# A change to a kernel

A Trainium2 kernel in Tile. Each change is traced through the code before it is run; then its result is given, and at the end why.

## The inputs

From the reference program:

~~~python
D_MODEL = 1024
BATCH = 1
SEQ = 1024
DEPTH = 2
DEC_BATCH = 1
DEC_SEQ = 32
PAST_LEN = 128
CHUNK = 64
N_META = 16
Q_BLOCK = 128
SCAN_BLOCK = 64
EPS = 1e-6
L2_EPS = 1e-6
GROUP_W = D_MODEL // 4
MIX_W = 4 * GROUP_W
A_HEADS = 4
A_NOPE = 64
A_ROPE = 32
A_V = GROUP_W // A_HEADS
A_QRANK = 192
A_KVRANK = 128
A_SCALE = (A_NOPE + A_ROPE) ** -0.5
ROPE_BASE = 10000.0
B_HEADS = 4
B_HD = GROUP_W // B_HEADS
B_W_LORA = 64
B_A_LORA = 64
B_G_LORA = 128
B_GN_EPS = 64e-5
C_HEADS = 4
C_P = GROUP_W // C_HEADS
C_GROUPS = 2
C_N = 64
C_CONV = 4
C_CONV_CH = GROUP_W + 2 * C_GROUPS * C_N
D_HEADS = 4
D_DK = GROUP_W // D_HEADS
D_DV = GROUP_W // D_HEADS
D_CONV = 4
D_CONV_CH = 3 * GROUP_W
D_FF = 2816
FFN_CONV = 3
A_COLS = A_QRANK + A_KVRANK + A_ROPE
B_COLS = 3 * GROUP_W + B_W_LORA + B_A_LORA + B_G_LORA
C_COLS = GROUP_W + C_CONV_CH + C_HEADS
D_COLS = D_CONV_CH + GROUP_W + 2 * D_HEADS
IN_COLS = A_COLS + B_COLS + C_COLS + D_COLS
_first_inputs = setup_inputs
~~~

The reference program's inputs, by name, type and shape:

~~~text
x_prompt: float32 [1, 1024, 1024]
x_sample: float32 [1, 32, 1024]
cache_mla_ckv: float32 [2, 1, 128, 128]
cache_mla_krope: float32 [2, 1, 128, 32]
state_rwkv: float32 [2, 1, 4, 64, 64]
state_rwkv_shift: float32 [2, 1, 1024]
state_ssd: float32 [2, 1, 4, 64, 64]
state_ssd_conv: float32 [2, 1, 3, 512]
state_gdn: float32 [2, 1, 4, 64, 64]
state_gdn_conv: float32 [2, 1, 3, 768]
state_ffn_conv: float32 [2, 1, 2, 5632]
meta_tokens: float32 [16, 1024]
norm1_g: float32 [2, 1024]
w_in: float32 [2, 1024, 3180]
a_gq: float32 [2, 192]
a_wuq: float32 [2, 192, 384]
a_gkv: float32 [2, 128]
a_wuk: float32 [2, 128, 256]
a_wuv: float32 [2, 128, 256]
a_gout: float32 [2, 256]
b_mu: float32 [2, 1024]
b_w0: float32 [2, 256]
b_w2: float32 [2, 64, 256]
b_a0: float32 [2, 256]
b_a2: float32 [2, 64, 256]
b_g2: float32 [2, 128, 256]
b_kk: float32 [2, 256]
b_ka: float32 [2, 256]
b_rk: float32 [2, 4, 64]
b_gnw: float32 [2, 256]
b_gnb: float32 [2, 256]
c_convw: float32 [2, 4, 512]
c_convb: float32 [2, 512]
c_dtb: float32 [2, 4]
c_alog: float32 [2, 4]
c_d: float32 [2, 4]
c_gnorm: float32 [2, 256]
d_convw: float32 [2, 4, 768]
d_alog: float32 [2, 4]
d_dtb: float32 [2, 4]
d_gnorm: float32 [2, 64]
w_out: float32 [2, 1024, 1024]
norm2_g: float32 [2, 1024]
f_wup: float32 [2, 1024, 5632]
f_convw: float32 [2, 3, 5632]
f_wdown: float32 [2, 2816, 1024]
final_g: float32 [1024]
~~~

## The kernel

This version passes the check below. Parts that the changes do not touch are left out, as marked.

~~~python
import math
import numpy as np
import concourse.bass as bass
import concourse.tile as tile
from concourse import mybir
F32 = mybir.dt.float32
F32R = mybir.dt.float32r
AF = mybir.ActivationFunctionType
ALU = mybir.AluOpType
AX = mybir.AxisListType
PSUM = bass.MemoryType.PSUM
DRAM = bass.MemoryType.DRAM
# ... lines 13 to 23 left out
TH = HS + NPR
XBLK = [(0, 308), (308, 384), (692, 384)]
HBLK = [(0, 320), (320, 384), (704, 384)]
NBLK = 3
BATCH = [(0, 0, 3), (0, 3, 2), (1, 5, 3), (1, 8, 3), (2, 11, 3), (2, 14, 3)]
NSLOT = 17
DFF = 2816
NFF = 22
FG = [(2 * i, 2) for i in range(NFF // 2)]
NF = 5
TI = 800
RB = 0.4
RC = 3.0
RA = 1.0
# ... lines 38 to 43 stand in the diff
KH = 4
EPS = 1e-6
A_SCALE = 96 ** -0.5
DEC = math.exp(-0.5)
BIG = 2.0 ** 62
NEG = -1e30
SIDES = ("right", "left")
B_ORDER = [f"b{i}" for i in (6, 7, 0, 1, 2, 3, 4, 5)]
FIRST = B_ORDER[:NF]
_A, _B, _C, _D = 0, 352, 1376, 2148
CPERM = [64 * (2 * g + a) + d for a in range(2) for g in range(2) for d in range(64)]
def _win_cols():
    r = lambda a, n: list(range(a, a + n))
# ... lines 57 to 74 left out
WIN_IDX = {n: i for i, n in enumerate(WIN_ORDER)}
# ... lines 76 to 78 left out
for _n, _k in (("g1", 8), ("g2", 8), ("mu", 8), ("w0", 2), ("a0", 2), ("kk", 2), ("ka", 2), ("rk", 2), ("gnw", 2),
# ... lines 80 to 93 left out
for _n, _k in (("ones", 128), ("cst", 8), ("ident", 128), ("blk", 128), ("mb", 256), ("mk", 256), ("mm", 128), ("sneg", 64),
# ... lines 95 to 98 left out
def _consts():
    c = np.zeros((P, NC0), np.float32)
    def put(n, a):
        o, k = _C0[n]
        a = np.asarray(a, np.float32).reshape(a.shape[0], -1)
        assert a.shape[1] == k, (n, a.shape, k)
        c[:a.shape[0], o:o + k] = a
    put("ident", np.eye(128))
# ... lines 107 to 144 left out
    cs = np.zeros((128, 8))
    cs[:] = [1.0, EPS, 64e-5, math.log(0.125), 0, 0, 0, 0]
    put("cst", cs)
    return c
def _rope_tables():
    half = 16
    inv = np.power(np.float32(10000.0), -np.arange(half, dtype=np.float32) / np.float32(half)).astype(np.float32)
    pos = np.zeros(TH, np.float32)
    pos[:NS] = 128 + np.arange(NS)
    pos[HS:] = np.arange(NPR) - NM
    ang = (pos[None, :] * inv[:, None]).astype(np.float32)
    cos, sin = np.cos(ang), np.sin(ang)
    c32 = np.concatenate([cos, cos], 0)
    s32 = np.concatenate([-sin, sin], 0)
    return np.stack([np.tile(c32, (4, 1)), np.tile(s32, (4, 1))], 1).astype(np.float32)
MPB = dict(u=11, U=5, v=2, i=4, w=9, w1=2, w2=1, w4=1, w5=1, xc=2, a0=1, ld=1, k=4, st=3)
MPD = dict(u=14, U=4, v=3, i=5, w=4, w1=2, w2=1, w4=1, w5=1, xc=2, ld=1, k=4, st=3)
# ... lines 162 to 168 stand in the diff
class Net:
    def __init__(self, nc, tc, io):
# ... lines 171 to 176 stand in the diff
        return f"{s}_{self.n}"
    def cc(self, n, lo=0, k=None, p0=0, p1=P):
        o, kk = _C0[n]
        k = kk - lo if k is None else k
        return self.const[p0:p1, o + lo:o + lo + k]
    def vec(self, n, i, p0=0, p1=P):
        o, k = _V[n]
        return self.vecs[p0:p1, o + i:o + i + 1]
    def vecr(self, n):
        o, k = _V[n]
        return self.vecs[:, o:o + k]
    def wv(self, n, i, p0=0, p1=P):
        o, k = _W[n]
        return self.drv[p0:p1, o + i:o + i + 1]
    def wvr(self, n):
        o, k = _W[n]
        return self.drv[:, o:o + k]
    def one(self, p0=0, p1=P):
        return self.cc("cst", 0, 1, p0, p1)
# ... lines 196 to 202 stand in the diff
        self.nc.vector.tensor_tensor(out, a, b, op=ALU.mult)
    def stt(self, out, a, s, b, op0, op1):
        self.nc.vector.scalar_tensor_tensor(out, a, s, b, op0=op0, op1=op1)
    def ts(self, out, a, s1, s2=None, op0=ALU.mult, op1=None):
        if s2 is None:
            self.nc.vector.tensor_scalar(out, a, s1, None, op0=op0)
        else:
            self.nc.vector.tensor_scalar(out, a, s1, s2, op0=op0, op1=op1)
    def cp(self, out, in_):
        self.nc.vector.tensor_copy(out, in_)
    def acp(self, out, in_):
        self.nc.scalar.copy(out, in_)
    def dma(self, out, in_):
        self.nc.sync.dma_start(out=out, in_=in_)
    def rsqrt(self, out, in_, scale, eps, tmp):
        p0, p1 = 0, out.shape[0]
        self.act(tmp, in_, AF.Ln, scale=scale, bias=self.cc("cst", eps, 1, p0, p1))
        self.act(out, tmp, AF.Exp, scale=-0.5)
    def sigmoid_from_exp(self, out, e):
        self.ts(e, e, BIG, 1.0, ALU.min, ALU.add)
# ... lines 223 to 230 left out
    def load_w(self, src, n=1024, act_hi=True, pool=None):
# ... lines 232 to 238 left out
        self.dma(raw[:, :n] if len(src.shape) == 2 else raw.rearrange("p (m c) -> p m c", m=src.shape[1]), src)
        self.split(hi[:, :n], lo[:, :n], raw[:, :n], act_hi)
        return hi, lo
    def dense(self, ps, w, xs, c0, n, off=0, first=True, last=True):
        hi, lo = w
        nk = len(xs)
        for k, (xh, xl) in enumerate(xs):
            a, b = off + k * P, off + (k + 1) * P
            self.mm(ps, hi[:, a:b], xh[:, c0:c0 + n], start=first and k == 0, stop=False)
# ... lines 248 to 251 left out
    def mean_sq(self, xt, n, late=False):
        t = lambda tag: self.sp.tile([P, 384], F32, tag=tag, name=self.nm(tag))
        ps = self.pp.tile([P, 512], F32, tag="g", name=self.nm("nps"))
        accs = [t("na") for _ in range(2)]
        if late:
            for k in range(KD):
                sq = t("nt")
                self.act(sq[:, :n], xt[k], AF.Square)
                self.mm(ps[:, :n], self.cc("ones"), sq[:, :n], k == 0, k == KD - 1)
        else:
            for e in range(2):
                acc = accs[e]
                self.act(acc[:, :n], xt[4 * e], AF.Square)
                for k in range(4 * e + 1, 4 * e + 4):
                    sq = t("nt")
                    self.act(sq[:, :n], xt[k], AF.Square)
                    (self.nc.vector, self.nc.gpsimd)[e].tensor_tensor(acc[:, :n], acc[:, :n], sq[:, :n], op=ALU.add)
            self.tt(accs[0][:, :n], accs[0][:, :n], accs[1][:, :n], ALU.add)
            self.mm(ps[:, :n], self.cc("ones"), accs[0][:, :n])
# ... lines 271 to 273 left out
    def norm(self, xt, b, hs):
        n = XBLK[b][1]
        r = self.mean_sq(xt, n)
        for k in range(KD):
            t = self.sp.tile([P, 384], F32, tag="nt", name=self.nm("nt"))
            self.stt(t[:, :n], xt[k], self.vec("g1", k), r[:, :n], ALU.mult, ALU.mult)
# ... lines 280 to 288 left out
    def norm2(self, xt, b):
        n = XBLK[b][1]
        r = self.mean_sq(xt, n, b == 2)
        def scale(k):
            t = xt[k] if b else self.sp.tile([P, 384], F32, tag="nt", name=self.nm("nt"))[:, :n]
            self.stt(t, xt[k], self.vec("g2", k), r[:, :n], ALU.mult, ALU.mult)
# ... lines 295 to 302 left out
    def w_in_tile(self, l, nme, hs, done, pool=None):
        with self.tc.high_priority(HPO):
            w = self.load_w(self.io["win"][l, WIN_IDX[nme]], pool=pool)
        def block(b):
# ... lines 307 to 309 left out
            with self.tc.high_priority(HPO):
                done(nme, b, n, ps)
        return block
    def raw_tile(self, nme, b, n, ps, hist, h):
# ... lines 314 to 319 left out
        self.acp(rt[:, 3:3 + n], ps[:, :n])
# ... lines 321 to 327 left out
    def done_b(self, nme, b, n, ps):
# ... lines 329 to 332 left out
        self.stt(o[:, :n], rt[:, 2:2 + n], self.vec("mu", i), o[:, :n], ALU.mult, ALU.add)
# ... lines 334 to 342 left out
    def done_conv(self, nme, b, n, ps, i, hist, cw, bias, ocv, dst):
# ... lines 344 to 350 left out
        for w in (2, 1, 0):
            self.stt(t[:, :n], rt[:, w:w + n], self.vec(cw, 4 * i + w), t[:, :n], ALU.mult, ALU.add)
# ... lines 353 to 376 left out
    def done_a(self, nme, b, n, ps):
# ... lines 378 to 381 left out
        self.acp(t[0:r, :n], ps[0:r, :n])
        if i == 2:
            self.cp(self.sm[96:108, c0:c0 + n], ps[96:108, :n])
            self.smalls(b)
        self.dma(self.ain[b][0:r, i, :n], t[0:r, :n])
    def smalls(self, b):
# ... lines 388 to 399 left out
        self.stt(sp, q(tmp, 0), 0.0, sp, ALU.max, ALU.add)
        self.ts(q(tmp, 2), sp, self.wv("nal", 0, 0, 12))
        for bi, (blk, s0, ns) in enumerate(BATCH):
            if blk == b:
                w = 64 * ns
                cs = slice(64 * s0 - c0, 64 * s0 - c0 + w)
                self.nc.vector.tensor_tensor_scan(cum[:, cs], self.cc("scan", 0 if bi == 0 else 64, w, 64, 76),
                                                  q(tmp, 2)[:, cs], 0.0, op0=ALU.mult, op1=ALU.add)
# ... lines 408 to 410 left out
        for src, sel, c, k in ((self.sm[64:76], (64, 76), 0, 4), (self.sm[0:12], (0, 12), 4, 2)):
            ps = self.pp.tile([P, 512], F32, tag="e", name=self.nm("colp"))
            pv = ps[:, :ns * k].rearrange("p (s c) -> p s c", c=k)
            for half in range(2):
                for s in range(ns):
                    self.mm(pv[64 * half:64 * half + 64, s], src[:, 64 * (s0 + s):64 * (s0 + s) + 64],
                            self.cc("selc", 6 * half + c, k, *sel))
            self.cp(self.cols[:, s0:s0 + ns, c:c + k], pv)
    def attn_setup(self, l):
        t = lambda tag, shape, a: a.tile(shape, F32, tag=tag, name=self.nm(tag))
        q = self.aq
        self.wukv = t("wukv", [P, 512], q)
        self.dma(self.wukv, self.io["wukv"][l])
        cckv = t("cckv", [P, 128], q)
        self.dma(cckv, self.io["cckv"][l])
        ckr = t("ckr", [P, 128], q)
        self.dma(ckr[64:96], self.io["ckr"][l])
        self.wuq0 = t("wuq0", [P, 512], q)
        self.wuq1 = t("wuq1", [P, 512], q)
        self.dma(self.wuq0, self.io["wuq"][l, 0:128])
        self.dma(self.wuq1[0:64], self.io["wuq"][l, 128:192])
# ... lines 432 to 437 left out
        self.cp(self.K[64:96, :, NPR:NPR + 128], ckr[64:96].unsqueeze(1).to_broadcast([32, 4, 128]))
        self.k_nope(cckv, 0, 128, NPR)
        self.v_tile(cckv[:, 0:128], 9)
    def k_nope(self, src, s0, n, dst):
        for p in range(2):
            ps = self.pp.tile([P, 512], F32, tag="g", name=self.nm("kps"))
            self.mm(ps[:, :n], self.wukv[:, 128 * p:128 * p + 128], src[:, s0:s0 + n])
            self.acp(self.K[0:64, 2 * p, dst:dst + n], ps[0:64, :n])
            self.acp(self.K[0:64, 2 * p + 1, dst:dst + n], ps[64:128, :n])
    def v_tile(self, src, i, n=P):
        ps = self.pp.tile([P, 512], F32, tag="g", name=self.nm("vps"))
        self.mm(ps[0:n, :256], src, self.wukv[:, 256:512])
        self.acp(self.V[0:n, i].rearrange("p r (b d) -> p r b d", b=3)[:, :, 0:3:2, :],
                 ps[0:n, :256].rearrange("p (r b d) -> p r b d", r=2, b=2))
    def attn_prep(self, l, b):
        c0, n = HBLK[b]
        t = lambda tag, shape=(P, 384): self.aq.tile(list(shape), F32, tag=tag, name=self.nm(tag))
# ... lines 455 to 460 left out
        self.dma(rope[:, :, :n], self.io["rope"][:, :, c0:c0 + n])
# ... lines 462 to 464 left out
        ps = pg()
        self.mm(ps[:, :n], self.cc("ones"), sq[:, :n])
        r = t("at")
        self.rsqrt(r[:, :n], ps[:, :n], 1.0 / 128, 1, sq[:, :n])
        self.stt(cn[:, :n], cn[:, :n], self.vec("gkv", 0), r[:, :n], ALU.mult, ALU.mult)
        self.dma(self.io["o_ckv"][l][:, c0:c0 + n], cn[:, :n])
        ps = pg()
        self.mm(ps[64:96, :n], self.cc("perm", 0, 32, 64, 96), mix[64:96, :n])
# ... lines 473 to 476 left out
        self.tt(kr[64:96, :n], kr[64:96, :n], kr2[64:96, :n], ALU.add)
        self.dma(self.io["o_kr"][l][:, c0:c0 + n], kr[64:96, :n])
        yield
        for a0, a1, dst in [(0, NS, NPR + 128), (HS, n, 0)] if b == 0 else [(0, n, c0 - HS)]:
            m = a1 - a0
            self.nc.gpsimd.tensor_copy(self.K[64:96, :, dst:dst + m],
                                       kr[64:96, a0:a1].unsqueeze(1).to_broadcast([32, 4, m]))
            self.k_nope(cn, a0, m, dst)
        if b == 0:
            self.v_tile(cn[:, 0:NS], 10, NS)
            ps = pg()
            for h in range(4):
                H, v = slice(32 * h, 32 * h + 32), slice(64 * h, 64 * h + 64)
                self.mm(ps[H, :256], cn[:, NS:64], self.wukv[:, 256:512])
                self.acp(self.V[H, 0, 0, 64 * (h % 2):64 * (h % 2) + 64], ps[H, v])
# ... lines 492 to 498 left out
        self.tt(sq0[0:64, :n], sq0[0:64, :n], sq1[0:64, :n], ALU.add)
        ps = pg()
        self.mm(ps[:, :n], self.cc("ones"), sq0[:, :n])
# ... lines 502 to 525 left out
    def attn_score(self, Q, h, c, nq, nk, s, pm, banks):
        nc = self.nc
        W = self.aq.tile([P, 1040], F32, tag="W", name=self.nm("W"))
# ... lines 529 to 548 left out
        M = nmx[0:nq, 0:1]
        if npc > 1:
            M = nmx[0:nq, 3:4]
            nc.vector.tensor_reduce(M, nmx[0:nq, 0:npc], axis=AX.X, op=ALU.min)
        for ps, k0, k1 in pcs:
# ... lines 554 to 557 left out
        self.nc.tensor.matmul(out, a, self.cc("ident"), start=True, stop=True, is_transpose=True)
    def attn_turn(self, srcs, nq, tag):
        ps = self.pp.tile([P, 512], F32, tag=tag, name=self.nm("trp"))
# ... lines 561 to 566 left out
    def attn_out(self, l, b):
# ... lines 568 to 576 left out
        st = None
        for u in units + [None]:
            new = None
            if u is not None:
                s, c, nq, nk, h = u
                if h == 0:
                    pm = self.aq.tile([P, 4, 32], F32, tag="pm", name=self.nm("pm"))
                    self.nc.gpsimd.memset(pm, 0.0)
                    O = self.pp.tile([P, 512], F32, tag="c", name=self.nm("O"))
                    st = pm, O
# ... lines 587 to 593 left out
        w, r = (self.aq.tile([P, 1040], F32, tag="W", name=self.nm("W")) for _ in range(2))
        sq = w[:, 0:768].rearrange("p (a n) -> p a n", a=2)
        self.act(sq[:, :, :n], oc[:, :, :n], AF.Square)
        ps = self.pp.tile([P, 512], F32, tag="h", name=self.nm("aps"))
# ... lines 598 to 604 left out
    def attn_value(self, s, c, nq, nk, h, pm, O, W, banks, oc):
# ... lines 606 to 609 left out
        for i in range(0, len(src), 4):
            part = src[i:i + 4]
# ... lines 612 to 615 left out
        ps = self.pp.tile([P, 512], F32, tag="h", name=self.nm("trp"))
# ... lines 617 to 627 left out
        for hh in range(2):
            D, S = slice(64 * hh, 64 * hh + 64), slice(64 - 64 * hh, 128 - 64 * hh)
            self.act(r[D, :, :nq], O4[S, hh, :, :nq], AF.Ln)
        self.act(r[:, :, :nq], r[:, :, :nq], AF.Exp, scale=-1.0)
        for hh in range(2):
            D = slice(64 * hh, 64 * hh + 64)
# ... lines 634 to 642 left out
    def u(self, s, shape=(P, 384)):
        return self.mp.tile(list(shape), F32, tag="u", name=self.nm(s))
# ... lines 645 to 647 left out
        return self.mp.tile(list(shape), F32, tag="U", name=self.nm(s))
    def w(self, s, shape):
        return self.mp.tile(list(shape), F32, tag="w", name=self.nm(s))
# ... lines 651 to 654 left out
    def st(self, s):
        return self.mp.tile([P, 2, 64], F32, tag="st", name=self.nm(s))
    def w2(self, s):
        return self.mp.tile([P, 256], F32, tag="w2", name=self.nm(s))
    def ps(self, tag, s="mps"):
        t = self.pm[tag]
        if len(t) > 1:
            self.pk = 1 - self.pk
            t = t[self.pk]
        return self.pp.tile([P, 512], F32, tag=t, name=self.nm(s))
    def head_sums(self, x, W, tag="g"):
        ps = self.ps(tag)
# ... lines 667 to 670 left out
    def tok(self, src, n, s):
        ps = self.ps("g", s)
# ... lines 673 to 679 left out
    def inv_base(self, LM, n):
# ... lines 681 to 683 left out
        L = LM.rearrange("p a s t d -> p (a s) t d")[:, :, 0, :]
# ... lines 685 to 692 left out
        D = self.dp.tile([q, P, 16], F32, tag=f"ivd{self.pm['t']}{n}", name=self.nm("ivd"), bufs=4)
# ... lines 694 to 696 left out
        X, XT = XX[:, 0], XX[:, 1]
# ... lines 698 to 722 left out
    def inv_levels(self, LM, xc, n):
        q = 2 * n
        L = LM.rearrange("p a s t d -> p (a s) t d")[:, :, 0, :]
# ... lines 726 to 733 left out
        X, XT = full
        H = [slice(0, 64), slice(64, 128)]
# ... lines 736 to 738 left out
        bank = lambda s: self.ps("i", s)[:, :64 * q].rearrange("p (q d) -> p q d", d=64)
        N = v(self.iv("ivn"))
        self.mul(N, L, self.cc("m16").unsqueeze(1).to_broadcast([P, q, 64]))
        ps = bank("ivP")
# ... lines 743 to 748 left out
        ps = bank("ivQ")
# ... lines 750 to 755 left out
        ps = bank("ivR")
# ... lines 757 to 762 left out
        ps = bank("ivP")
# ... lines 764 to 769 left out
        ps = bank("ivR")
# ... lines 771 to 780 left out
        self.R = self.st("R")
        self.dma(self.R, self.io["s_rwkv"][l])
    def b_front(self, l, bi):
        nc = self.nc
        blk, s0, n = BATCH[bi]
        W = 64 * n
        c0 = 64 * s0
        off = c0 - HBLK[blk][0]
        first = bi == 0
        X = self.mp.tile([P, 8, 192], F32, tag="ld", name=self.nm("bx"))
# ... lines 791 to 794 left out
        g4 = lambda t: t[:, :2 * W].rearrange("p (a s t) -> p a s t", a=2, s=n)
# ... lines 796 to 803 left out
        for p in range(2):
            cs = slice(128 * p, 128 * p + 128)
# ... lines 806 to 809 left out
        for p in range(2):
            cs = slice(128 * p, 128 * p + 128)
# ... lines 812 to 822 left out
        for c_ in (0, W):
            nc.vector.tensor_tensor_scan(cum[:, c_:c_ + W], self.cc("scan", 0 if first else 64, W), sw[:, c_:c_ + W],
                                         0.0, op0=ALU.mult, op1=ALU.add)
# ... lines 826 to 828 left out
        if first:
            m = 4
            h5 = c4[:, :, 0, :].rearrange("p a (e t) -> p a e t", e=2)
            self.cp(inn[:, :, 0:2], h5[:, :, :, 15])
            self.cp(inn[:, :, 2:4], c4[:, :, 1:3, 31])
            self.tt(h5, h5, inn[:, :, 0:2].unsqueeze(3).to_broadcast([P, 2, 2, 32]), ALU.subtract)
            self.tt(c4[:, :, 1:3], c4[:, :, 1:3], inn[:, :, 2:4].unsqueeze(3).to_broadcast([P, 2, 2, 64]), ALU.subtract)
        else:
            m = n
            self.cp(inn[:, :, 0:n], c4[:, :, :, 31])
# ... lines 839 to 842 left out
        if first:
            self.cp(end[:, :, 0:2], g4(E1)[:, :, 0, 31:64:32])
            self.cp(end[:, :, 2:4], g4(E1)[:, :, 1:3, 63])
        else:
            self.cp(end[:, :, 0:n], g4(E1)[:, :, :, 63])
# ... lines 848 to 853 left out
        self.act(sq[:, :2 * W], hs, AF.Ln, bias=self.cc("cst", 1, 1))
        self.act(sq[:, :2 * W], sq[:, :2 * W], AF.Exp, scale=-0.5)
        for p in range(2):
            self.stt(f(kk)[:, p], k[:, p], vec("kk", p), f(sq)[:, p], ALU.mult, ALU.mult)
        yield
        k2 = self.u("k2")
        for p in range(2):
            self.ts(f(k2)[:, p], f(a)[:, p], vec("ka", p), self.wv("oka", p), ALU.mult, ALU.add)
        self.mul(f(k2), f(k2), k)
        AR = self.U("AR", (P, 2, n, 2, 64))
# ... lines 864 to 866 left out
        if first:
# ... lines 868 to 875 left out
        if first:
            A0 = self.mp.tile([P, 2, 2, 64], F32, tag="a0", name=self.nm("A0"))
            nc.gpsimd.memset(A0, 0.0)
            self.cp(A0[:, :, :, 0:32], AR[:, :, 0, :, 0:32])
        bv = self.u("bv")
        for p in range(2):
            self.stt(f(bv)[:, p], r[:, p], vec("rk", p), f(k2)[:, p], ALU.mult, ALU.mult)
        hs = self.head_sums(f(bv), W)
        self.tt(f(bv), hs.rearrange("p (a w) -> p a w", a=2), v, ALU.mult)
        yield
        vt, bt, kt = self.u("vt"), self.u("bt"), self.u("kt")
        for src, dst, e in ((v, vt, 0), (f(be), bt, 1), (f(ka), kt, 0)):
            ps = self.tok(src, n, "tok")
            (self.cp if e else self.acp)(g4(dst), ps)
# ... lines 890 to 892 left out
        for src, dst, mask in ((be, Lb, "mb"), (ka, Lk, "mk")):
            for p in range(2):
                ps = self.ps("g", "gram")
                pv = ps[:, :128 * n].rearrange("p (s x) -> p s x", s=n)
                for j in range(n):
                    for h in range(2):
                        H = slice(64 * h, 64 * h + 64)
                        self.mm(pv[H, j], f(src)[H, p, 64 * j:64 * j + 64], AR[H, p, j].rearrange("p t d -> p (t d)"))
                d3 = dst[:, p].rearrange("p s t d -> p s (t d)")
                gen = self.cc(mask, 128, 128).unsqueeze(1)
                if first:
                    self.mul(d3[:, 0], pv[:, 0], self.cc(mask, 0, 128))
                    self.mul(d3[:, 1:n], pv[:, 1:n], gen.to_broadcast([P, n - 1, 128]))
                else:
                    self.mul(d3, pv, gen.to_broadcast([P, n, 128]))
                yield
        xc = self.inv_base(Lb, n)
        return dict(xc=xc, AR=AR, A0=A0 if first else None, Lb=Lb, Lk=Lk, vt=vt, bt=bt, kt=kt, bv=bv, gate=gate, inn=inn, end=end)
    def b_inv(self, l, bi, c):
        c["TT"] = yield from self.inv_levels(c["Lb"], c["xc"], BATCH[bi][2])
    def b_chain(self, l, bi, c):
        blk, s0, n = BATCH[bi]
        W = 64 * n
        c0 = 64 * s0
        first = bi == 0
# ... lines 918 to 921 left out
        HS_ = [slice(0, 64), slice(64, 128)]
        R = self.R
# ... lines 924 to 926 left out
        for j in range(n):
            segs = [(0, 32), (32, 64)] if (first and j == 0) else [(0, 64)]
            Rin = self.k("Rin")
            self.tt(Rin, R, inn[:, :, segi:segi + 1].to_broadcast([P, 2, 64]), ALU.mult)
            st = A0 if first and j == 0 else AR[:, :, j]
            wp_ = self.ps("c")
            wv = wp_[:, :128].rearrange("p (a d) -> p a d", a=2)
            for p in range(2):
                for h, H in enumerate(HS_):
                    self.mm(wv[H, p], Lk[H, p, j, 0], vt[H, p, j], True, False)
                for h, H in enumerate(HS_):
                    self.mm(wv[H, p], st[H, p, 0], Rin[H, p], False, True)
            Ws = self.k("Ws")
            self.cp(Ws, wv)
            up = self.ps("c")
            uv = up[:, :128].rearrange("p (a d) -> p a d", a=2)
            for p in range(2):
                for H in HS_:
                    self.mm(uv[H, p], TT[H, p, j], Ws[H, p])
            Us = self.k("Us")
            self.act(Us, uv, AF.Copy, scale=-1.0)
            for si, (a0, a1) in enumerate(segs):
                sp_ = self.ps("c")
                sv = sp_[:, :128].rearrange("p (a d) -> p a d", a=2)
                for p in range(2):
                    for h, H in enumerate(HS_):
                        S = slice(64 * h + a0, 64 * h + a1)
                        self.mm(sv[H, p], kt[S, p, j], vt[S, p, j], True, False)
                    for h, H in enumerate(HS_):
                        S = slice(64 * h + a0, 64 * h + a1)
                        self.mm(sv[H, p], bt[S, p, j], Us[S, p], False, True)
                Rn = self.st("R")
                if si == 0:
                    self.tt(Rn, Rin, sv, ALU.add)
                    self.mul(Rn, Rn, end[:, :, segi:segi + 1].to_broadcast([P, 2, 64]))
                else:
                    self.tt(Rn, sv, end[:, :, segi:segi + 1].to_broadcast([P, 2, 64]), ALU.mult)
                segi += 1
                R = Rn
                if first and j == 0 and si == 0:
                    self.dma(self.io["o_srwkv"][l, 0], Rn)
            ov = self.ps("c")[:, :128].rearrange("p (a d) -> p a d", a=2)
            for p in range(2):
                for h, H in enumerate(HS_):
                    self.mm(ov[H, p], vt[H, p, j], Lk[H, p, j, 1], True, False)
                for h, H in enumerate(HS_):
                    self.mm(ov[H, p], Us[H, p], Lb[H, p, j, 1], False, False)
                for h, H in enumerate(HS_):
                    self.mm(ov[H, p], Rin[H, p], st[H, p, 1], False, True)
            self.acp(o4[:, :, j], ov)
            yield
        self.R = R
        if bi == len(BATCH) - 1:
            self.dma(self.io["o_srwkv"][l, 1], R)
        W2 = slice(0, 2 * W)
        hs = self.head_sums(f(oc), W, "c")
        self.stt(oc[:, W2], hs, -1.0 / 64, oc[:, W2], ALU.mult, ALU.add)
        self.act(mu[:, W2], oc[:, W2], AF.Square)
        hs = self.head_sums(f(mu), W, "c")
        self.act(mu[:, W2], hs, AF.Ln, scale=1.0 / 64, bias=self.cc("cst", 2, 1))
        self.act(mu[:, W2], mu[:, W2], AF.Exp, scale=-0.5)
        self.mul(oc[:, W2], oc[:, W2], mu[:, W2])
        for p in range(2):
            self.act(f(oc)[:, p], f(oc)[:, p], AF.Identity, scale=vec("gnw", p), bias=vec("gnb", p))
        self.tt(oc[:, W2], oc[:, W2], bv[:, W2], ALU.add)
        self.mul(oc[:, W2], oc[:, W2], gate[:, W2])
        self.y_out(1, f(oc), c0, W)
    def d_setup(self, l):
        self.S = self.st("S")
        self.dma(self.S, self.io["s_gdn"][l])
    def decays(self, sel, col, s0, n, first, strict):
        W = 64 * n
        cs = slice(64 * s0, 64 * s0 + W)
        gp = self.ps("g", "gp")
        for p in range(2):
            self.mm(gp[:, p * W:p * W + W], self.cc(sel, 128 * p, 128, 64, 76), self.sm[64:76, cs])
        Eg, x = self.u("Eg"), self.u("dx")
        g4 = lambda t: t[:, :2 * W].rearrange("p (a s t) -> p a s t", a=2, s=n)
        self.act(Eg[:, :2 * W], gp[:, :2 * W], AF.Exp)
        gc = self.cols[:, s0:s0 + n, col:col + 2].rearrange("p s a -> p a s").unsqueeze(3).to_broadcast([P, 2, n, 64])
        self.tt(g4(x), g4(gp), gc, ALU.subtract)
        if first:
            self.tt(g4(x)[:, :, 0], g4(x)[:, :, 0], self.cc("mm", 0, 64).unsqueeze(1).to_broadcast([P, 2, 64]), ALU.min)
# ... lines 1010 to 1013 left out
        if strict:
            D = self.U("D", (P, 2, n, 2, 64))
            inc = D[:, :, :, 1, :]
            self.act(inc, g4(x), AF.Exp)
            self.tt(D[:, :, :, 0, :], inc, self.cc("sneg").unsqueeze(1).unsqueeze(1).to_broadcast([P, 2, n, 64]), ALU.mult)
        else:
            D = self.u("D")
            inc = g4(D)
            self.act(inc, g4(x), AF.Exp)
        self.cp(last[:, :, 0:n], inc[:, :, :, 63])
        if first:
            for h in range(2):
                H = slice(64 * h, 64 * h + 32)
                self.cp(last[H, :, 0], inc[H, :, 0, 31])
        return Eg, D, last
    def mmb(self, n):
        return self.cc("mm", 64, 64).unsqueeze(1).unsqueeze(1).to_broadcast([P, 2, n, 64])
    def d_front(self, l, bi):
        nc = self.nc
        blk, s0, n = BATCH[bi]
        W = 64 * n
        c0 = 64 * s0
        off = c0 - HBLK[blk][0]
        first = bi == 0
        X = self.mp.tile([P, 6, 192], F32, tag="ld", name=self.nm("dx"))
# ... lines 1039 to 1041 left out
        g4 = lambda t: t[:, :2 * W].rearrange("p (a s t) -> p a s t", a=2, s=n)
        sl = lambda x: x.rearrange("p a (s t) -> p a s t", s=n)
        W2 = slice(0, 2 * W)
        Eg, D, last = self.decays("selD", 0, s0, n, first, True)
        bp = self.ps("g", "bp")
        for p in range(2):
            self.mm(f(bp)[:, p], self.cc("selD", 128 * p, 128, 32, 44), self.sm[32:44, c0:c0 + W])
# ... lines 1049 to 1053 left out
        self.act(rq[:, W2], hs, AF.Ln, bias=self.cc("cst", 1, 1))
        self.act(rq[:, W2], rq[:, W2], AF.Exp, scale=-0.5, bias=self.cc("cst", 3, 1))
# ... lines 1056 to 1058 left out
        self.act(rq[:, W2], hs, AF.Ln, bias=self.cc("cst", 1, 1))
        self.act(rq[:, W2], rq[:, W2], AF.Exp, scale=-0.5)
        self.mul(f(Kn), k, f(rq))
        yield
        self.tt(KQ[:, :, :, 0, :], g4(Kn), g4(bp), ALU.mult)
        Vb, Kg, Qg = self.u("Vb"), self.u("Kg"), self.u("Qg")
        self.tt(f(Vb), v, f(bp), ALU.mult)
        self.mul(g4(Kg), KQ[:, :, :, 0, :], g4(Eg))
        self.mul(g4(Qg), KQ[:, :, :, 1, :], g4(Eg))
        if first:
            nc.gpsimd.memset(g4(Kg)[:, :, 0, 32:64], 0.0)
            nc.gpsimd.memset(g4(Qg)[:, :, 0, 32:64], 0.0)
        vt, kd = self.u("vt"), self.u("kd")
        self.acp(g4(vt), self.tok(f(Vb), n, "tok"))
        yield
        self.mul(g4(kd), self.tok(f(Kn), n, "tok"), last[:, :, 0:n].unsqueeze(3).to_broadcast([P, 2, n, 64]))
        vt, kd = g4(vt), g4(kd)
        yield
        L = self.U("L", (P, 2, n, 2, 64))
        for p in range(2):
            ps = self.ps("g", "gram")
            pv = ps[:, :128 * n].rearrange("p (s x) -> p s x", s=n)
            for j in range(n):
                for h in range(2):
                    H = slice(64 * h, 64 * h + 64)
                    self.mm(pv[H, j], f(Kn)[H, p, 64 * j:64 * j + 64], KQ[H, p, j].rearrange("p t d -> p (t d)"))
            self.mul(L[:, p].rearrange("p s t d -> p s (t d)"), pv, D[:, p].rearrange("p s t d -> p s (t d)"))
            yield
        xc = self.inv_base(L, n)
        return dict(xc=xc, Eg=Eg, L=L, vt=vt, kd=kd, Kg=Kg, Qg=Qg)
    def d_inv(self, l, bi, c):
        c["TT"] = yield from self.inv_levels(c["L"], c["xc"], BATCH[bi][2])
    def d_chain(self, l, bi, c):
        blk, s0, n = BATCH[bi]
        W = 64 * n
        c0 = 64 * s0
        first = bi == 0
        Eg, L, vt, kd, Kg, Qg, TT = (c[k] for k in ("Eg", "L", "vt", "kd", "Kg", "Qg", "TT"))
        f = lambda t: t[:, :2 * W].rearrange("p (a w) -> p a w", a=2)
        g4 = lambda t: t[:, :2 * W].rearrange("p (a s t) -> p a s t", a=2, s=n)
        W2 = slice(0, 2 * W)
# ... lines 1100 to 1102 left out
        HS_ = [slice(0, 64), slice(64, 128)]
        S = self.S
        oc, sq = self.v("oc"), self.v("osq")
        for j in range(n):
            segs = [(0, 32), (32, 64)] if (first and j == 0) else [(0, 64)]
            zp = self.ps("c")
            zv = zp[:, :128].rearrange("p (a d) -> p a d", a=2)
            for p in range(2):
                for H in HS_:
                    self.mm(zv[H, p], g4(Kg)[H, p, j], S[H, p])
            Zs = self.k("Zs")
            self.tt(Zs, vt[:, :, j], zv, ALU.subtract)
            up = self.ps("c")
            uv = up[:, :128].rearrange("p (a d) -> p a d", a=2)
            for p in range(2):
                for H in HS_:
                    self.mm(uv[H, p], TT[H, p, j], Zs[H, p])
# ... lines 1120 to 1132 stand in the diff
                    for p in range(2):
                        self.stt(Sn[:, p], S0[:, p], f(Eg)[:, p, e:e + 1], sv[:, p], ALU.mult, ALU.add)
                else:
                    self.cp(Sn, sv)
# ... lines 1137 to 1148 stand in the diff
        if bi == len(BATCH) - 1:
            self.dma(self.io["o_sgdn"][l, 1], S)
        self.act(sq[:, W2], oc[:, W2], AF.Square)
        hs = self.head_sums(f(sq), W, "c")
        self.act(sq[:, W2], hs, AF.Ln, scale=1.0 / 64, bias=self.cc("cst", 1, 1))
        self.act(sq[:, W2], sq[:, W2], AF.Exp, scale=-0.5)
        self.stt(oc[:, W2], oc[:, W2], self.vec("dgn", 0), sq[:, W2], ALU.mult, ALU.mult)
        self.mul(oc[:, W2], oc[:, W2], z[:, W2])
        self.y_out(3, f(oc), c0, W)
    def c_setup(self, l):
        self.T = self.st("T")
        self.dma(self.T, self.io["s_ssd"][l])
    def c_front(self, l, bi):
        nc = self.nc
        blk, s0, n = BATCH[bi]
        W = 64 * n
        c0 = 64 * s0
        off = c0 - HBLK[blk][0]
        first = bi == 0
        X = self.mp.tile([P, 6, 192], F32, tag="ld", name=self.nm("cx"))
        self.dma(X[:, 0:6, :W], self.cin[blk][:, :, off:off + W])
        x, z, Bm, Cm = X[:, 0:2, :W], X[:, 2:4, :W], X[:, 4, :W], X[:, 5, :W]
        f = lambda t: t[:, :2 * W].rearrange("p (a w) -> p a w", a=2)
        g4 = lambda t: t[:, :2 * W].rearrange("p (a s t) -> p a s t", a=2, s=n)
        W2 = slice(0, 2 * W)
        HS_ = [slice(0, 64), slice(64, 128)]
        Eg, D, last = self.decays("selC", 2, s0, n, first, False)
        Ce = self.u("Ce")
        self.mul(f(Ce), Cm.unsqueeze(1).to_broadcast([P, 2, W]), f(Eg))
        if first:
# ... lines 1179 to 1198 stand in the diff
        self.tt(g4(xe), g4(xd), last[:, :, 0:n].unsqueeze(3).to_broadcast([P, 2, n, 64]), ALU.mult)
        return dict(x=x, z=z, Eg=Eg, xd=xd, xe=xe, M=M, Ce=Ce, btv=btv)
    def c_inv(self, l, bi, c):
        yield
    def c_chain(self, l, bi, c):
        blk, s0, n = BATCH[bi]
        W = 64 * n
        c0 = 64 * s0
        first = bi == 0
        x, z, Eg, xd, xe, M, Ce, btv = (c[k] for k in ("x", "z", "Eg", "xd", "xe", "M", "Ce", "btv"))
        f = lambda t: t[:, :2 * W].rearrange("p (a w) -> p a w", a=2)
        g4 = lambda t: t[:, :2 * W].rearrange("p (a s t) -> p a s t", a=2, s=n)
# ... lines 1211 to 1245 stand in the diff
        for a in range(2):
            self.stt(f(y)[:, a], x[:, a], self.vec("cd", a), f(y)[:, a], ALU.mult, ALU.add)
        self.mul(f(y), f(y), z)
        self.act(sq[:, W2], y[:, W2], AF.Square)
        ps = self.ps("c", "rms")
        for a in range(2):
            self.mm(ps[:, :W], self.cc("ones"), f(sq)[:, a], a == 0, a == 1)
        r = self.v("r")
        self.rsqrt(r[:, :W], ps[:, :W], 1.0 / 256, 1, sq[:, :W])
        for a in range(2):
            self.stt(f(y)[:, a], f(y)[:, a], self.vec("cgn", a), r[:, :W], ALU.mult, ALU.mult)
        self.y_out(2, f(y), c0, W)
    def pipeline(self, l, g, lag):
        front, inv, chain = (getattr(self, f"{g}_{s}") for s in ("front", "inv", "chain"))
        st = {}
        nb = len(BATCH)
        for i in range(nb + 2 * lag):
            if lag and i >= 2 * lag:
                yield from chain(l, i - 2 * lag, st.pop(i - 2 * lag))
            if lag and lag <= i < nb + lag:
                yield from inv(l, i - lag, st[i - lag])
            if i < nb:
                st[i] = yield from front(l, i)
            if not lag:
                yield from inv(l, i, st[i])
                yield from chain(l, i, st.pop(i))
# ... lines 1272 to 1300 left out
    def w_part(self, l, b, src, xt=None, ys=None):
        c0, n = XBLK[b]
        ys = ys or self.y_tiles((1, 2), b)
        for m in range(KD):
            if m % 2 == 0:
                w = self.load_w(self.io["wout"][l, m // 2, 0])
# ... lines 1307 to 1313 left out
            self.tt(x, x, ps[:, :n], ALU.add)
# ... lines 1315 to 1327 left out
    def w_out(self, l, xdram):
        sa, sb = SIDES[l % 2], SIDES[1 - l % 2]
        xq = self.new("xq", {f"x{p}": 2 for p in range(KD // 2)}, side=sa)
        fq = self.new("fq", dict(x=KD // 2, y=8, g=4), side=sa)
        xt = {}
        for b in [*range(NFB, NBLK), *range(NFB)]:
            part = b >= NFB
            if part:
                ys = self.y_tiles((1, 2), b)
            xt[b] = self.x_block(xq if b else fq, b, xdram if part else self.xpart, None if b else "x")
            if part:
# ... lines 1339 to 1352 left out
        ws = [self.load_w(self.io["wout"][l, m2, 1], pool=None if m2 < 2 else fq) for m2 in range(4)]
        ya = {b: self.y_tiles((0,), b) for b in range(2)}
        for b in range(NBLK):
# ... lines 1356 to 1359 left out
            for m in range(KD):
# ... lines 1361 to 1364 left out
                with self.tc.high_priority(HPO):
                    self.tt(xt[b][m], xt[b][m], ps[:, :n], ALU.add)
                self.dma(self.xres[m][:, c0:c0 + n], xt[b][m])
            if b == 0:
                self.aq.release()
                self.ap.release()
                self.ha = self.new("ha", dict(h0=16, h1=8), side=sb)
                self.h0 = self.pairs(self.ha, 308, KD, "h0")
                self.h1 = self.pair_tiles(self.ha, KD, "h1")
            if b == 2:
                with self.tc.high_priority(HPO):
# ... lines 1376 to 1390 left out
        H = KH // 2
# ... lines 1392 to 1402 left out
        for p in range(H):
            self.tt(a21[p], a21[p], a22[p], ALU.add)
# ... lines 1405 to 1414 left out
    def ffn_w(self, l, j):
        raws, ws = [], []
        for i in range(2):
            raw = self.wp.tile([P, 1024], F32, tag="wraw", name=self.nm("wraw"))
            self.dma(raw, self.io["wup"][l, 2 * j + i])
# ... lines 1420 to 1428 left out
        g(B11, B22, B11, ALU.add)
        g(B21, B21, B11, ALU.subtract)
        src = (B11, B12, B22, B21)
        T = [self.ffn_t(j, i) for i in range(2)]
        for t, x in zip(T, src):
            self.split(*t, x)
        yield
        T += [self.ffn_t(j, i) for i in range(2, 4)]
        for t, x in zip(T[2:], src[2:]):
            self.split(*t, x)
        yield ws, T
    def ffn(self, l, after):
        io = self.io
        sa = SIDES[l % 2]
        wt = self.wt = self.new("wt", dict(whi=2, wlo=2, rt=4, hb=3), side=sa)
# ... lines 1444 to 1447 left out
        W = {}
        H = {}
        def conv(rt, src, hist, i2, n):
# ... lines 1451 to 1453 left out
            for wi in (1, 0):
                self.stt(t[:, :n], rt[:, 1 + wi:1 + wi + n], self.vecs[:, o0 + 3 * i2 + wi:o0 + 3 * i2 + wi + 1],
                         t[:, :n], ALU.mult, ALU.add)
# ... lines 1457 to 1464 left out
        def up0(j):
            with self.tc.high_priority(HPO):
# ... lines 1467 to 1476 left out
            for i in range(2):
# ... lines 1478 to 1481 left out
                self.acp(rt[:, 3:3 + n], ps[:, :n])
# ... lines 1483 to 1486 left out
        def up12(j):
            n = 384
            (G, V), (T2, T1, T3, T4) = W.pop(j)
# ... lines 1490 to 1499 left out
            p6, p5, p7 = product("g", T2, S2), product("c", T1, S1), product("h", T3, S3)
            self.acp(c1, product("g", G, A11))
            self.tt(u2, p6, c1, ALU.add)
            self.tt(u4, p5, u2, ALU.add)
            self.tt(u3, p7, u2, ALU.add)
            self.tt(r(1, 1), p5, u3, ALU.add)
            self.tt(r(1, 0), product("e", T4, A22), u3, ALU.add)
            self.tt(r(0, 0), product("i", G, A12, 512), c1, ALU.add)
            self.tt(r(0, 1), product("g", V, S4, 512), u4, ALU.add)
# ... lines 1509 to 1526 left out
        xq = self.new("xe", {f"x{p}": 2 for p in range(KD // 2)}, side=sa)
        gq = self.new("gq", dict(gr=3), side=sa)
# ... lines 1529 to 1595 left out
    def mixers(self, l, hs, xdram):
# ... lines 1597 to 1600 left out
        pc, pb = new("mc", MPC, side=sb), new("mb", MPB, side=sb)
        self.mp, self.pm = pb, PMB
        self.b_setup(l)
        def rest():
# ... lines 1605 to 1612 left out
            cp = self.under(self.pipeline(l, "c", 0), pc, PMC)
# ... lines 1614 to 1664 left out
    def first(self, l, hs, pool):
# ... lines 1666 to 1692 left out
    def run(self):
        nc, tc, io = self.nc, self.tc, self.io
        with tc.tile_pool(name="cp", bufs=1) as cp_, tc.tile_pool(name="wp", bufs=2) as wp, \
# ... lines 1696 to 1762 left out
        return self.pool.tile(shape, dtype, tag=tag, name=name, bufs=self.bufs.get(tag, 1))
# ... lines 1764 to 1850 left out
def _unpack(o):
# ... lines 1852 to 1857 left out
    for k, e in (("s", 0), ("p", 1)):
# ... lines 1859 to 1863 left out
        cc = cv(o["o_cconv"][:, :, e], 3)[..., np.argsort(CPERM + list(range(256, 512)))]
        res[k] += [b, sh, c, cc, d, cv(o["o_dconv"][:, :, e], 3), fc]
    return tuple(np.ascontiguousarray(a) for a in [yp, ys] + res["p"] + res["s"])
def _build(nc, shapes):
    io = {n: nc.dram_tensor(n, s, F32, kind="ExternalInput").ap() for n, s in shapes.items()}
    for n, s in _OUTS.items():
        io[n] = nc.dram_tensor(n, s, F32, kind="ExternalOutput").ap()
# ... lines 1871 to 1880 left out
~~~

## The check

Each version is built for the chip and then run in the instruction-level simulator with its race detector on. The run must end, and the outputs must be finite and agree with the reference within bounds. A version can fail by a data race, a semaphore race, a deadlock, NaN or inf, wrong values, a read of memory that it has not written, or a refusal by the build. The simulator fills memory that was never written with NaN and refuses most reads of bytes that still belong to an earlier tile. Tile gives a tile its slot at its first write; tiles of one tag take their slots in the order in which the code first writes them, while other ready work may be reordered; a deadlock over slots is found when the kernel is built. The race detector takes semaphore waits and drains, with what follows from them, as order. Queue order serves between TensorE's matmuls and transposes, except in the row-tile case below; on another engine it does not order a compute instruction's write after an earlier compute instruction's read, whatever the distance. It also counts as data races, when nothing orders them, two engines on one PSUM bank and 32-partition quadrant, reads included; two matmuls from different row tiles of one tiling mode into one bank and quadrant; and two Pool instructions in which different Q7 cores both read or both write the same 16 partitions, the cores being counted from each operand's start partition. A wait on an engine's compute instruction covers its earlier compute instructions. Most reads of SBUF or PSUM bytes last written under another tensor's name are refused, padding included.

## Change 1, to the kernel above

~~~diff
--- before.py
+++ after.py
@@ -38,6 +38,7 @@
 RW = 0.8
 RD = 0.6
 HPO = 3000
+HPG = 3000
 SPB = 7
 NFB = 2
 NTB = 2
@@ -162,7 +163,7 @@
 PMB = dict(g="g", c="ch", i="i", t="b")
 PMD = dict(g="d", c="e", i="i", t="d")
 PMC = dict(g="e", c="e")
-MPC = dict(u=6, v=3, w=2, ld=1, st=3)
+MPC = dict(u=6, v=3, w=2, ld=1, st=5)
 APB = dict(Q=3)
 AQB = dict(araw=2, at=5, cn=2)
 ARB = dict(W=2, pt=2, nmx=3, pm=2)
@@ -171,6 +172,7 @@
         self.nc, self.tc, self.io = nc, tc, io
         self.pk = 0
         self.n = 0
+        self.run_of = None
         self.prev = {}
     def nm(self, s):
         self.n += 1
@@ -196,7 +198,14 @@
     def act(self, out, in_, f, scale=1.0, bias=0.0):
         self.nc.scalar.activation(out, in_, f, bias=bias, scale=scale)
     def mm(self, out, lhsT, rhs, start=True, stop=True):
-        self.nc.tensor.matmul(out, lhsT, rhs, start=start, stop=stop)
+        small = max(lhsT.shape[0], lhsT.shape[1]) <= 64
+        key = out.tensor.name if small else None
+        if small and key == self.run_of:
+            with self.tc.high_priority(HPG):
+                self.nc.tensor.matmul(out, lhsT, rhs, start=start, stop=stop)
+        else:
+            self.nc.tensor.matmul(out, lhsT, rhs, start=start, stop=stop)
+        self.run_of = key
     def tt(self, out, a, b, op):
         self.nc.vector.tensor_tensor(out, a, b, op=op)
     def mul(self, out, a, b):
@@ -1120,13 +1129,20 @@
             Us = self.k("Us")
             self.acp(Us, uv)
             S0 = S
+            sp_ = self.ps("c")[:, :384].rearrange("p (s a d) -> p s a d", s=3, a=2)
             for si, (a0, a1) in enumerate(segs):
-                sp_ = self.ps("c")
-                sv = sp_[:, :128].rearrange("p (a d) -> p a d", a=2)
                 for p in range(2):
                     for h, H in enumerate(HS_):
                         R = slice(64 * h + a0, 64 * h + a1)
-                        self.mm(sv[H, p], kd[R, p, j], Us[R, p])
+                        self.mm(sp_[H, si, p], kd[R, p, j], Us[R, p])
+            ov = sp_[:, 2]
+            for p in range(2):
+                for H in HS_:
+                    self.mm(ov[H, p], Us[H, p], L[H, p, j, 1], True, False)
+                for H in HS_:
+                    self.mm(ov[H, p], S0[H, p], g4(Qg)[H, p, j], False, True)
+            for si, (a0, a1) in enumerate(segs):
+                sv = sp_[:, si]
                 Sn = self.st("S")
                 if si == 0:
                     e = 64 * j + a1 - 1
@@ -1137,12 +1153,6 @@
                 S = Sn
                 if first and j == 0 and si == 0:
                     self.dma(self.io["o_sgdn"][l, 0], Sn)
-            ov = self.ps("c")[:, :128].rearrange("p (a d) -> p a d", a=2)
-            for p in range(2):
-                for H in HS_:
-                    self.mm(ov[H, p], Us[H, p], L[H, p, j, 1], True, False)
-                for H in HS_:
-                    self.mm(ov[H, p], S0[H, p], g4(Qg)[H, p, j], False, True)
             self.acp(g4(oc)[:, :, j], ov)
             yield
         self.S = S
@@ -1179,20 +1189,19 @@
             nc.gpsimd.memset(f(Ce)[:, :, 32:64], 0.0)
         ps = self.ps("g", "gram")
         pv = ps[:, :W].rearrange("p (s t) -> p s t", s=n)
+        pb = ps[:, W:2 * W].rearrange("p (s d) -> p s d", s=n)
         for j in range(n):
             for H in HS_:
                 self.mm(pv[H, j], Bm[H, 64 * j:64 * j + 64], Cm[H, 64 * j:64 * j + 64])
+        for j in range(n):
+            for h, H in enumerate(HS_):
+                self.mm(pb[H, j], Bm[H, 64 * j:64 * j + 64], self.cc("ident", 64 * h, 64, 64 * h, 64 * h + 64))
         M = self.u("M")
         self.tt(g4(M), pv.unsqueeze(1).to_broadcast([P, 2, n, 64]), g4(D), ALU.mult)
         bt = self.u("bt")
         btv = bt[:, :W].rearrange("p (s d) -> p s d", s=n)
-        yield
-        ps = self.ps("g", "tok")
-        pv = ps[:, :W].rearrange("p (s d) -> p s d", s=n)
-        for j in range(n):
-            for h, H in enumerate(HS_):
-                self.mm(pv[H, j], Bm[H, 64 * j:64 * j + 64], self.cc("ident", 64 * h, 64, 64 * h, 64 * h + 64))
-        self.acp(btv, pv)
+        self.acp(btv, pb)
+        yield
         xd, xe = self.u("xd"), self.u("xe")
         dt = self.cols[:, s0:s0 + n, 4:6].rearrange("p s a -> p a s").unsqueeze(3).to_broadcast([P, 2, n, 64])
         self.tt(g4(xd), self.tok(x, n, "tok"), dt, ALU.mult)
@@ -1211,35 +1220,37 @@
         W2 = slice(0, 2 * W)
         HS_ = [slice(0, 64), slice(64, 128)]
         y, sq = self.v("y"), self.v("ysq")
+        segs = [(j, a0, a1) for j in range(n) for a0, a1 in ([(0, 32), (32, 64)] if first and j == 0 else [(0, 64)])]
+        sv = self.ps("c")[:, :128 * len(segs)].rearrange("p (s a d) -> p s a d", a=2, d=64)
+        for i, (j, a0, a1) in enumerate(segs):
+            for g in range(2):
+                R = slice(64 * g + a0, 64 * g + a1)
+                self.mm(sv[HS_[g], i], btv[R, j], g4(xe)[R, :, j])
         T = self.T
+        before = {}
+        for i, (j, a0, a1) in enumerate(segs):
+            before.setdefault(j, T)
+            Tn = self.st("T")
+            if a0 == 0:
+                e = 64 * j + a1 - 1
+                for a in range(2):
+                    self.stt(Tn[:, a], T[:, a], f(Eg)[:, a, e:e + 1], sv[:, i, a], ALU.mult, ALU.add)
+            else:
+                self.cp(Tn, sv[:, i])
+            T = Tn
+            if first and i == 0:
+                self.dma(self.io["o_sssd"][l, 0], Tn)
+        yield
+        yv = self.ps("c")[:, W2].rearrange("p (a w) -> p a w", a=2)
         for j in range(n):
-            segs = [(0, 32), (32, 64)] if (first and j == 0) else [(0, 64)]
             cs = slice(64 * j, 64 * j + 64)
-            yv = self.ps("c")[:, :128].rearrange("p (a d) -> p a d", a=2)
             for a in range(2):
                 for H in HS_:
-                    self.mm(yv[H, a], g4(xd)[H, a, j], g4(M)[H, a, j], True, False)
+                    self.mm(yv[H, a, cs], g4(xd)[H, a, j], g4(M)[H, a, j], True, False)
                 for H in HS_:
-                    self.mm(yv[H, a], T[H, a], f(Ce)[H, a, cs], False, True)
-            self.acp(f(y)[:, :, cs], yv)
-            T0 = T
-            for si, (a0, a1) in enumerate(segs):
-                sp_ = self.ps("c")
-                sv = sp_[:, :128].rearrange("p (a d) -> p a d", a=2)
-                for g in range(2):
-                    R = slice(64 * g + a0, 64 * g + a1)
-                    self.mm(sv[HS_[g]], btv[R, j], g4(xe)[R, :, j])
-                Tn = self.st("T")
-                if si == 0:
-                    e = 64 * j + a1 - 1
-                    for a in range(2):
-                        self.stt(Tn[:, a], T0[:, a], f(Eg)[:, a, e:e + 1], sv[:, a], ALU.mult, ALU.add)
-                else:
-                    self.cp(Tn, sv)
-                T = Tn
-                if first and j == 0 and si == 0:
-                    self.dma(self.io["o_sssd"][l, 0], Tn)
-            yield
+                    self.mm(yv[H, a, cs], before[j][H, a], f(Ce)[H, a, cs], False, True)
+        self.acp(f(y), yv)
+        yield
         self.T = T
         if bi == len(BATCH) - 1:
             self.dma(self.io["o_sssd"][l, 1], T)
~~~

### Trace

1. The hunks, in order.
- Hunk 1: new constant `HPG = 3000`.
- Hunk 2: pool `MPC`, tag `st` goes from 3 to 5 slots of [128, 2, 64] fp32.
- Hunk 3: new field `run_of`.
- Hunk 4: `mm` raises the priority of a small matmul that follows another small matmul into the same output tensor.
- Hunks 5 and 6 (`d_chain`): the state products and `ov` now share one PSUM tile `sp_` of 384 columns (tag "e" under `PMD`). The `ov` matmuls move ahead of the `Sn` updates.
- Hunk 7 (`c_front`): the gram `pv` and the transposed `pb` share one PSUM tile (tag "e" under `PMC`). The second `ps("g", "tok")` is removed.
- Hunk 8 (`c_chain`): all segment products go into one PSUM tile `sv`, all `Tn` are computed next, and all of `y` goes into one tile `yv`.

2. `mm` priority. Can it reorder a `start=True`/`start=False` pair? The pair writes the same slice, so Tile tracks a write-after-write on it. Between different groups the columns or the partitions are disjoint. Tile's bank tracker gives two TensorE instructions on one bank queue order. With `HPG`, the first matmul of a run has normal priority and the rest are raised equally. A later group's `start=True` in the same quadrants landing between another group's pair would clear its bits. Whether the scheduler may do so is not visible in the printed code. The passing code already had this exposure between p=0 and p=1, and that does not close it. It stays a minor open risk.

3. Row tiles in `d_chain` for `first and j == 0`. `segs = [(0, 32), (32, 64)]`. The line is `self.mm(sp_[H, si, p], kd[R, p, j], Us[R, p])` with `R = slice(64*h + a0, 64*h + a1)`.
- si=0, h=0: R = 0:32, lhsT is 32×64, output partitions 0:64 (quadrants 0 and 1), columns 0:64 for p=0.
- si=0, h=1: R = 64:96, output partitions 64:128.
- si=1, h=0: R = 32:64, lhsT is 32×64, output partitions 0:64, columns 128:192.
- si=1, h=1: R = 96:128, output partitions 64:128.

The si=0 and si=1 matmuls for h=0 have the same tiling mode (K=32, M=64). They start on different row tiles (0 and 32) and write the same bank and the same quadrants 0 and 1. The same holds for rows 64 and 96 into quadrants 2 and 3.

4. What orders them? Before the change, `sp_ = self.ps("c")` stood inside the `si` loop. Each segment had its own PSUM tile, so it got either another bank or the same slot after a release, which waits on the VectorE reader of the previous tile. Now there is one tile, and all eight matmuls are issued back to back with no other engine's instruction among them. All read `Us` and `kd`, which were ready before the first one, so no semaphore wait falls between si=0 and si=1. Only queue order remains. The Trainium skill, "PSUM — Partial Sum Buffer", states that different row tiles may not access one bank at the same time. It adds that software must synchronise them, and that two such writes into one bank and quadrant raise a collision. The check refuses queue order across row tiles. Tile adds no wait between two TensorE writes into one tile. This is a data race, met in batch 0, j=0 of the D chain on every schedule.

5. Rest of `d_chain`. For middle and last trips, `segs = [(0, 64)]`: R equals H, so rows 0:64 write partitions 0:64 and rows 64:128 write partitions 64:128. One row tile serves each quadrant. `ov` uses K=64, a different tiling mode from the K=32 products in the first trip.
- Accumulation bits: `ov[H, p]` starts with True in columns 256+64p. It clears the bank's bits on those quadrants, but the `sv` products are finished single matmuls and keep their data.
- The pair for p=0 closes before p=1 opens, in program order.
- Columns 128:256 stay unwritten when there is one segment, and `sp_[:, si]` reads only si=0.
- `S0` is bound before the update, so `ov` reads the old state as before.
- The readers `stt` (VectorE) and `acp` (ScalarE) now share one bank. Tile serialises pairs of two engines on one bank of a tensor.

6. `c_front`. W = 192 or 128, so `pb` covers columns 192:384 or 128:256, inside 512. Both `pv[H, j]` and `pb[H, j]` use lhsT `Bm[H, ...]` with K=64, and the row tile equals the output half. The identity slice `cc("ident", 64*h, 64, 64*h, 64*h+64)` is unchanged. All are single matmuls. The VectorE `tt` and the ScalarE `acp` read one bank and are serialised by Tile. This place is sound.

7. `c_chain` products, batch 0, n=3. `segs` = (0,0,32), (0,32,64), (1,0,64), (2,0,64), so 4 × 128 = 512 columns, exactly one bank. The line is `self.mm(sv[HS_[g], i], btv[R, j], g4(xe)[R, :, j])`.
- i=0, g=0: R = 0:32, output partitions 0:64, columns 0:128.
- i=1, g=0: R = 32:64, output partitions 0:64, columns 128:256.

Again both are K=32, M=64, on different row tiles, into the same bank and quadrants, two instructions apart on the TensorE queue. The removed per-segment `sp_ = self.ps("c")` took its release wait with it. This is a second race of the same kind as in step 4, and it is also certain.

8. `st` slots in C. Batch 0 holds the initial `T` plus four `Tn`, five tiles. `before[0]` is the initial `T`, `before[1]` is Tn of i=1, and `before[2]` is Tn of i=2. The initial `T` stays live until the `yv` matmuls, so five slots are needed and `st=5` gives them. Later batches hold the carried `T` plus three or two new tiles, at most four. No slot deadlock arises here. The growth is 2 × 512 B = 1 KiB per partition; the total cannot be formed from the printed lines.

9. PSUM tag "e" in C. `yv` is first written after all readers of `sv` in program order, and those readers need only `st` slots, so even one slot suffices. The values match the old code. `a0 == 0` uses the current `T`, which equals the old `T0`. The second segment resets by `cp`. `yv` spans at most 384 columns, and within each partition half each True/False pair closes before the next opens.

10. Weighing. No build refusal or deadlock follows from the printed lines; the 1 KiB SBUF growth is the only open space question. Two certain faults stand, steps 4 and 7. In each, K=32 matmuls from row tiles 0 and 32 (and 64 and 96) write one PSUM bank and quadrant, ordered only by the TensorE queue. Whichever chain reaches batch 0 first meets it in layer 0. The priority reordering of step 2 is only possible and ranks below. The forecast is a data race reported on the shared PSUM bank.

Verdict before the run: it fails with a data race (chance of passing: 10 in 100).

### Result

The version failed with a data race.

~~~text
PsumBankConflict: PSUM bank conflict (core 0): PE WRITE(mps_760_4347) and the earlier PE WRITE(mps_760_4347) both use PSUM bank 4, partitions 0-31, and nothing orders them: the earlier instruction is PE instruction #2248 and engine PE is only synchronized with PE instructions through #2233. PSUM collision: two Tensor Engine matmuls from different row tiles (stationary operands at SBUF partitions 0 and 32, tiling mode 32x64) write the same PSUM bank quadrant (partitions 0-63 and 0-63) without ordering. The PE array runs different row tiles of one tiling mode concurrently; on trn2 this is NRT error 1004 (PSUM_COLLISION) at 4 or more fp32 columns per matmul and silently wrong sums at 1-2 columns.
Prior Instruction I-4348 :  PE Matmult out=[dt.float32@mps_760_4347_set:[[512, 64], [1, 128]]] in=[dt.float32@xe_756_4329_set:[[384, 32], [192, 2], [1, 64]], dt.float32@bt_754_4326_set:[[384, 32], [1, 64]]] start_tensor_calc=True stop_tensor_calc=True tile_size=(32, 64) tile_position=(0, 0) 
Current Instruction I-4350 :  PE Matmult out=[dt.float32@mps_760_4347_set+128:[[512, 64], [1, 128]]] in=[dt.float32@xe_756_4329_set+12288:[[384, 32], [192, 2], [1, 64]], dt.float32@bt_754_4326_set+12288:[[384, 32], [1, 64]]] start_tensor_calc=True stop_tensor_calc=True tile_size=(32, 64) tile_position=(32, 0) 
~~~

## Trying a fix

Step 7 found this fault: I-4348 is the i=0, g=0 product from partition 0 and I-4350 the i=1, g=0 product from partition 32, both 32x64 into `mps_760_4347`, bank 4, with PE synchronized only through #2233 against #2248. Step 4 names its twin in `d_chain`; both need separate tiles with the reader between.

~~~diff
--- before.py
+++ after.py
@@ -1130,11 +1130,11 @@
             self.acp(Us, uv)
             S0 = S
-            sp_ = self.ps("c")[:, :384].rearrange("p (s a d) -> p s a d", s=3, a=2)
-            for si, (a0, a1) in enumerate(segs):
-                for p in range(2):
-                    for h, H in enumerate(HS_):
-                        R = slice(64 * h + a0, 64 * h + a1)
-                        self.mm(sp_[H, si, p], kd[R, p, j], Us[R, p])
-            ov = sp_[:, 2]
+            sp_ = self.ps("c")[:, :256].rearrange("p (s a d) -> p s a d", s=2, a=2)
+            a0, a1 = segs[0]
+            for p in range(2):
+                for h, H in enumerate(HS_):
+                    R = slice(64 * h + a0, 64 * h + a1)
+                    self.mm(sp_[H, 0, p], kd[R, p, j], Us[R, p])
+            ov = sp_[:, 1]
             for p in range(2):
                 for H in HS_:
@@ -1142,6 +1142,14 @@
                 for H in HS_:
                     self.mm(ov[H, p], S0[H, p], g4(Qg)[H, p, j], False, True)
+            self.acp(g4(oc)[:, :, j], ov)
             for si, (a0, a1) in enumerate(segs):
-                sv = sp_[:, si]
+                if si == 0:
+                    sv = sp_[:, 0]
+                else:
+                    sv = self.ps("c")[:, :128].rearrange("p (a d) -> p a d", a=2)
+                    for p in range(2):
+                        for h, H in enumerate(HS_):
+                            R = slice(64 * h + a0, 64 * h + a1)
+                            self.mm(sv[H, p], kd[R, p, j], Us[R, p])
                 Sn = self.st("S")
                 if si == 0:
@@ -1154,5 +1162,4 @@
                 if first and j == 0 and si == 0:
                     self.dma(self.io["o_sgdn"][l, 0], Sn)
-            self.acp(g4(oc)[:, :, j], ov)
             yield
         self.S = S
@@ -1222,23 +1229,26 @@
         y, sq = self.v("y"), self.v("ysq")
         segs = [(j, a0, a1) for j in range(n) for a0, a1 in ([(0, 32), (32, 64)] if first and j == 0 else [(0, 64)])]
-        sv = self.ps("c")[:, :128 * len(segs)].rearrange("p (s a d) -> p s a d", a=2, d=64)
-        for i, (j, a0, a1) in enumerate(segs):
-            for g in range(2):
-                R = slice(64 * g + a0, 64 * g + a1)
-                self.mm(sv[HS_[g], i], btv[R, j], g4(xe)[R, :, j])
+        cuts = [0, 1, 2, len(segs)] if first else [0, len(segs)]
         T = self.T
         before = {}
-        for i, (j, a0, a1) in enumerate(segs):
-            before.setdefault(j, T)
-            Tn = self.st("T")
-            if a0 == 0:
-                e = 64 * j + a1 - 1
-                for a in range(2):
-                    self.stt(Tn[:, a], T[:, a], f(Eg)[:, a, e:e + 1], sv[:, i, a], ALU.mult, ALU.add)
-            else:
-                self.cp(Tn, sv[:, i])
-            T = Tn
-            if first and i == 0:
-                self.dma(self.io["o_sssd"][l, 0], Tn)
+        for lo, hi in zip(cuts, cuts[1:]):
+            part = segs[lo:hi]
+            sv = self.ps("c")[:, :128 * len(part)].rearrange("p (s a d) -> p s a d", a=2, d=64)
+            for i, (j, a0, a1) in enumerate(part):
+                for g in range(2):
+                    R = slice(64 * g + a0, 64 * g + a1)
+                    self.mm(sv[HS_[g], i], btv[R, j], g4(xe)[R, :, j])
+            for i, (j, a0, a1) in enumerate(part):
+                before.setdefault(j, T)
+                Tn = self.st("T")
+                if a0 == 0:
+                    e = 64 * j + a1 - 1
+                    for a in range(2):
+                        self.stt(Tn[:, a], T[:, a], f(Eg)[:, a, e:e + 1], sv[:, i, a], ALU.mult, ALU.add)
+                else:
+                    self.cp(Tn, sv[:, i])
+                T = Tn
+                if first and lo == 0:
+                    self.dma(self.io["o_sssd"][l, 0], Tn)
         yield
         yv = self.ps("c")[:, W2].rearrange("p (a w) -> p a w", a=2)
~~~

Rows 0 and 32 no longer share a tile: a new tile takes another bank or waits for the old one's readers. Every reader of an "e" tile is written before the next tile, so one slot suffices. The C chain still needs five `st` tiles. K=32 and K=64 products share a D tile only at equal row starts. The remaining risk is a second fault hidden by the first, such as the priority change of `mm`. Chance of passing: 77 in 100.

The patched version passed the check.

The run confirms that separate tiles end the conflict; it was not run on a chip. The patch cures the fault. It gives up the single C tile in batch 0, and the cut before i=2 goes beyond the rule, since i=2 has another mode. "The C chain still needs five `st` tiles" is false: four serve. "both need separate tiles with the reader between" is too strong: two banks would do without it. "Every reader of an "e" tile" rests partly on left-out lines.

## Why change 1 failed

Different row tiles of one tiling mode may not write one PSUM bank and quadrant without synchronisation, and queue order does not count. The message and the Trainium skill, "PSUM — Partial Sum Buffer", agree on this. Before the change, `sp_ = self.ps("c")` inside the segment loop gave each segment its own tile. With 128 fp32 columns per matmul, a chip would raise error 1004 wherever the two overlap (not run).

The trace in hindsight. Step 7 decided it. Step 8 says that five slots are needed, which is false. The `Tn` of i=0 is read only by the DMA to `o_sssd`, because i=1 takes the `cp` branch and `before` does not keep it. Its slot can therefore come back for the `Tn` of i=3, and four slots would serve; the conclusion that no slot deadlock arises still holds. Step 10 left open which chain meets the race first; the message settles on the C chain. The race of step 4 was not reported, but the patched version removes that pattern too. The patched version leaves `mm` and `st=5` unchanged, so in the check the reordering doubt of step 2 and the space doubt of step 8 did not cause a failure. Step 2 rested on scheduler behaviour that is not printed, and step 8 on a total that the left-out lines hide.

To carry over. When a change merges several PSUM tiles into one, list for each matmul its stationary start partition, tiling mode and output quadrants. Two matmuls of one mode from different row tiles into one bank and quadrant need separate tiles, or a wait or an explicit drain between them, even when their columns are disjoint.
